# Macro-tiles 1 to 13 rotated without TensorE for the first column group: the split of work, the waits and the corner step that go with it

A Trainium2 kernel in Tile, reviewed for correctness before it was run.

## The reference

~~~python
import numpy as np
def setup_inputs():
    return {
        "x": np.random.randn(8192, 8192).astype(np.float32),
        "k": 1,
    }
def reference(x: np.ndarray, k: int) -> np.ndarray:
    return np.rot90(x, k)
import numpy as _np_drawn
_drawn = setup_inputs
def setup_inputs():
    _np_drawn.random.seed(146725708)
    return _drawn()
~~~

## The kernel before

This version passed the check below.

~~~python
import copy
import concourse.bass as bass
import concourse.tile as tile
from concourse import mybir
P = 128
R = 1024
T = R // P
W = 4096
G = 4
J = W // (G * P)
CH = G * P
F = G * R
SLOTS = T * J - 1
Q = 32
BY_DVE = 3
BY_POOL = 7
LAST_DVE = 6
LAST_POOL = 6
LAST_PE = [0, 1, 3, 5, 7]
BY_PE = [0]
EARLY = range(T + 2)
BOTH = EARLY[-4:]
END = T
H = 2
BUFS = 5
LINE = 1024
OFTEN = 4
FIRST_BUF = [0, 1, 2, 3, 4, 0, 1, 2, 4]
LOAD_BUF = {1: 0, 3: 3, 5: 1, 7: 2}
BACK, AGAIN = 6, 3
LEAD = 8.5
HEAD = 224
def whole_reads(nc):
    for fn in nc.m.functions:
        for block in fn.blocks:
            for n, ins in enumerate(block.instructions):
                if not isinstance(ins, mybir.InstDMACopy):
                    continue
                src = ins.ins[0]
                ap = [list(d) for d in src.ap]
                if len(ap) == 3 and ap[2][0] == 1 and ap[1][0] == ap[2][1]:
                    ap = [ap[0], [1, 1], [1, ap[1][1] * ap[2][1]]]
                    block.instructions[n] = copy.replace(
                        ins,
                        ins=[copy.replace(src, ap=ap)],
                        ant_dge_precooked=False,
                    )
class Rows:
    def __init__(self, x, top, few, cols):
        self.x, self.top, self.few, self.cols = x, top, few, cols
    def at(self, shift):
        if isinstance(shift, int):
            return self.x[self.top + shift : self.top + shift + P, self.cols][self.few, :]
        return self.x[bass.ds(self.top + shift, P), self.cols]
    def key(self):
        return (str(self.few), str(self.cols))
def key_of(v):
    if isinstance(v, bass.AP):
        return (v.tensor.name, v.offset, str(list(v.ap)))
    if isinstance(v, Rows):
        return v.key()
    return str(v)
class Op:
    def __init__(self, name, args, kwargs):
        self.name, self.args, self.kwargs, self.inc = name, args, kwargs, None
    def then_inc(self, sem, n=1):
        assert self.inc is None
        self.inc = (sem, n)
    def key(self):
        if self.name == "wait_ge":
            return (self.name, str(self.args[0]))
        named = sorted((k, key_of(v)) for k, v in self.kwargs.items())
        return (self.name, [key_of(v) for v in self.args], named, str(self.inc))
    def run(self, e, shift=0, value=None):
        if self.name == "wait_ge":
            e.wait_ge(self.args[0], self.args[1] if value is None else value)
            return
        kwargs = {k: v.at(shift) if isinstance(v, Rows) else v for k, v in self.kwargs.items()}
        i = getattr(e, self.name)(*self.args, **kwargs)
        if self.inc:
            i.then_inc(*self.inc)
class Program:
    def __init__(self):
        self.parts, self.now = {}, None
    def part(self, kk):
        self.now = self.parts.setdefault(kk, [])
    def __getattr__(self, name):
        def record(*args, **kwargs):
            op = Op(name, args, kwargs)
            self.now.append(op)
            return op
        return record
    def play(self, nc, e, first=None, times=0):
        span = range(first, first + 2 * times) if times else range(0)
        for kk, ops in self.parts.items():
            if kk not in span:
                for op in ops:
                    op.run(e)
            elif kk == first:
                self.loop(nc, e, first, times)
    def loop(self, nc, e, first, times):
        turns = [
            [op for kk in (first + 2 * i, first + 2 * i + 1) for op in self.parts[kk]]
            for i in range(times)
        ]
        for i, ops in enumerate(turns):
            assert len(ops) == len(turns[0]), (str(e.engine), i, len(ops), len(turns[0]))
            for a, b in zip(ops, turns[0]):
                assert a.key() == b.key(), (str(e.engine), i, a.key(), b.key())
        with nc.Fori(1, times + 1, engines=[e.engine]) as i:
            passed = nc.alloc_semaphore("passed") if e is nc.gpsimd else None
            waited = False
            for ops in zip(*turns):
                op = ops[0]
                if waited and op.name != "wait_ge" and passed is not None:
                    e.sem_inc(passed, 1)
                waited = op.name == "wait_ge"
                if op.name == "wait_ge":
                    n = [o.args[1] for o in ops]
                    step = n[1] - n[0]
                    assert n == [n[0] + k * step for k in range(times)]
                    assert n[0] > 0 and step >= 0
                    op.run(e, value=i * step + (n[0] - step) if step else n[0])
                    continue
                left = [v.top for o in ops for v in o.kwargs.values() if isinstance(v, Rows)]
                if left:
                    step = left[1] - left[0]
                    assert left == [left[0] + k * step for k in range(times)]
                    op.run(e, shift=i * step - step)
                else:
                    op.run(e)
def slot(kk, t, j):
    return t * J + j if kk % 2 == 0 else j * J + t
def kernel_body(tc: tile.TileContext, x: bass.AP, k: bass.AP, out: bass.AP):
    nc = tc.nc
    assert k == 1, f"only k=1 supported, got {k}"
    nc.at_finalize(whole_reads)
    N, M = x.shape
    dt = x.dtype
    macros = [(r0, c0) for r0 in range(0, N, R) for c0 in range(0, M, W)]
    KK = len(macros)
    n_out = KK * J
    n_load = KK * T
    assert T == J
    outs = [(kk, range(T), [j]) for kk in range(KK - 1) for j in range(J)]
    wide = T // END
    for t in range(0, T, END):
        outs.append((KK - 1, range(t, t + END), range(wide)))
    outs += [(KK - 1, range(T), [j]) for j in range(wide, J)]
    assert len(outs) == n_out
    outs = [(*o, [(j, g * P) for j in reversed(o[2]) for g in range(G)]) for o in outs]
    def by_pe(kk):
        if kk == 0:
            return list(range(J))
        if kk == KK - 1:
            return LAST_PE
        return BY_PE if kk < KK - 2 else [*range(0, J, 2), J - 1]
    def mixed(kk, j):
        return j == 0 and 0 < kk < KK - 1
    def whole(kk, t):
        return [j for j in by_pe(kk) if t == T - 1 or not mixed(kk, j)]
    def in_quadrants(kk, t, j):
        return j not in whole(kk, t)
    both = [mixed(kk, js[0]) for kk, _, js, _ in outs]
    moved = [in_quadrants(kk, 0, js[0]) for kk, _, js, _ in outs]
    FIRST = [n_out - J, n_out - J + 1]
    parts, evicted, seen = {}, {}, 0
    for n, (kk, ts, js, blocks) in enumerate(outs):
        if moved[n] and not both[n]:
            continue
        rows = len(ts) * P
        end = len(blocks) * rows
        ends = [F // H, F - CH, F] if kk < KK - 1 else [F // H, end]
        if kk < KK - 1 and js[0] == J - 1:
            ends = [F // H, F // H + rows, F]
        spans = [range(lo, hi, P) for lo, hi in zip([0, *ends], ends)]
        halves = [(i + (kk == KK - 1)) % H for i in range(len(spans))]
        order = [seen + i for i in range(len(spans))]
        if n in FIRST:
            tiles = [range(T // 2), range(T // 2, T)]
            if n == FIRST[0]:
                tiles = [range(T // 2), range(T // 2, T - 1), [T - 1]]
            spans = [[g * rows + t * P for g in range(G) for t in few] for few in tiles]
            halves = [1, 0, 0][: len(spans)]
            order = [seen, seen + 1, seen + 3] if n == FIRST[0] else [seen - 1, seen + 1]
        elif both[n]:
            spans = [[g * rows + (T - 1) * P for g in range(G)]]
        elif kk < KK - 1 and js[0] == 0:
            tiles = [range(T // 2), range(T // 2, T - 1), [T - 1]]
            spans = [[g * rows + t * P for g in range(G) for t in few] for few in tiles]
        parts[n] = []
        for span, h, k in zip(spans, halves, order):
            cols = [
                f
                for f in span
                if kk == KK - 1 or js[0] < J - 1 or ts[f % rows // P] < T - 1
            ]
            parts[n].append((k, h, tuple(cols)))
            evicted[k] = seen
            seen += 1
    def moved_until(n):
        return sum(moved[: n + 1])
    def turned_until(n):
        return sum(len(parts[i]) for i in range(n + 1) if i in parts)
    head = nc.alloc_sbuf_tensor("head", [P, HEAD], dt)
    ident, scratch = head[:, :P], head[:, P : P + 1]
    bufs = [nc.alloc_sbuf_tensor(f"buf{i}", [P, F], dt) for i in range(BUFS)]
    ring = nc.alloc_sbuf_tensor("ring", [P, SLOTS * CH], dt)
    for b in bufs:
        assert nc.lookup_mloc(b).addr % LINE == 0
    psum = nc.alloc_psum_tensor("psum", [P, F], mybir.dt.float32)
    ps = [psum[:, h * F // H : (h + 1) * F // H] for h in range(H)]
    corner = ps[1][:, F // H - CH :]
    s_id = nc.alloc_semaphore("s_id")
    s_land = [nc.alloc_semaphore(f"s_land{i}") for i in range(BUFS)]
    s_store = [nc.alloc_semaphore(f"s_store{i}") for i in range(BUFS)]
    s_rev = nc.alloc_semaphore("s_rev")
    s_half = nc.alloc_semaphore("s_half")
    s_ev = nc.alloc_semaphore("s_ev")
    s_corner = nc.alloc_semaphore("s_corner")
    s_freed = nc.alloc_semaphore("s_freed")
    s_act = nc.alloc_semaphore("s_act")
    s_dve = nc.alloc_semaphore("s_dve")
    s_pool = nc.alloc_semaphore("s_pool")
    def load_buf(m):
        if m < len(FIRST_BUF):
            return FIRST_BUF[m]
        return LOAD_BUF.get(m % T, OFTEN)
    def out_buf(n):
        e = n - (n_out - J)
        if e < 0:
            return load_buf(n + BACK + T if n % 2 else n - AGAIN + BACK + T)
        ends = [load_buf(n_load - 2), load_buf(n_load - 5), load_buf(n_load - 1)]
        ends += [load_buf(n_load - 7), load_buf(n_load - 3)]
        return ends[e % len(ends)]
    def before(n, b):
        return (
            [i for i in range(n_out) if i < n and out_buf(i) == b],
            [m for m in range(n_load) if m - LEAD < n and load_buf(m) == b],
        )
    def once(e):
        seen = {}
        def wait(sem, n):
            if seen.get(sem, 0) < n:
                seen[sem] = n
                e.wait_ge(sem, n)
        return wait
    def room_for(wait, n):
        b = out_buf(n)
        stores, loads = before(n, b)
        if stores and (not loads or stores[-1] > loads[-1] - LEAD):
            wait(s_store[b], 16 * len(stores))
        elif loads:
            taken(wait, loads[-1])
    def taken(wait, m):
        kk, t = divmod(m, T)
        wait(s_rev, max(rev[m, j] for j in range(J)))
        if t == T - 1 and kk < KK - 1:
            wait(s_corner, kk + 1)
    def strides(js, unit):
        for n in range(len(js), 0, -1):
            if len(js) % n:
                continue
            step = js[1] - js[0] if n > 1 else 1
            jump = js[n] - js[0] if n < len(js) else 0
            if js == [js[0] + i * jump + k * step for i in range(len(js) // n) for k in range(n)]:
                return [[jump * unit, len(js) // n]] * (n < len(js)) + [[step * unit, n]]
    def split(js):
        while js:
            n = max(n for n in range(1, len(js) + 1) if strides(js[:n], 1))
            yield js[:n]
            js = js[n:]
    pieces, rev = {}, {}
    done = 0
    for m in range(n_load):
        kk, t = divmod(m, T)
        here = whole(kk, t)
        rest = [j for j in range(J) if j not in here]
        if kk == KK - 1:
            got = [here, rest] if t < T - 1 else [here[:1], here[1:-1], rest, here[-1:]]
        elif t < T - 1:
            got = [here, rest]
        else:
            inner = [j for j in here if 0 < j < J - 1]
            got = [here[:1], [j for j in rest if j < J - 1], [J - 1], inner]
        got = [part for js in got for part in split(js)]
        pieces[m] = got
        for js in got:
            done += 1
            for j in js:
                rev[m, j] = done
    def at(v, first, dims):
        return bass.AP(
            tensor=v.tensor, offset=v[:, first : first + 1].offset, ap=[v.ap[0], *dims]
        )
    def landed(b, js):
        return at(bufs[b][:], (js[0] + 1) * CH - 1, [*strides(js, CH), [-1, CH]])
    def chunk(kk, t, js):
        if (kk, t, js[0]) == (KK - 1, T - 1, J - 1):
            return at(ring[:], 0, [[CH, 1], [1, CH]])
        places = [slot(kk, t, j) for j in js]
        assert max(places) < SLOTS
        return at(ring[:], places[0] * CH, [*strides(places, CH), [1, CH]])
    def moves(n, share):
        kk, ts, (j,), _ = outs[n]
        rows = len(ts) * P
        ends = (0, J - 1) if both[n] else (J - 1,)
        places = [slot(kk, t, j) for t in ts if t < T - 1 or j not in ends]
        ((step, tiles),) = strides(places, CH)
        for a, q in share:
            yield (
                at(
                    bufs[out_buf(n)][q * Q : q * Q + Q, :],
                    a * Q,
                    [[rows, G], [P, tiles], [1, Q]],
                ),
                at(
                    ring[a * Q : a * Q + Q, :],
                    places[0] * CH + q * Q,
                    [[P, G], [step, tiles], [1, Q]],
                ),
            )
    pairs = [(a, q) for a in range(P // Q) for q in range(P // Q)]
    def shares(n):
        d, g = (BY_DVE, BY_POOL) if n < n_out - J else (LAST_DVE, LAST_POOL)
        return pairs[:d], pairs[d : d + g], pairs[d + g :]
    def load(e, m, queue):
        r0, c0 = macros[m // T]
        b = load_buf(m)
        rows = slice(0, P)
        if m in BOTH:
            rows = slice(0 if queue is nc.scalar else 1, P, 2)
        r = r0 + m % T * P
        e.dma_start(
            out=bufs[b][rows, :], in_=Rows(x, r, rows, slice(c0, c0 + W))
        ).then_inc(s_land[b], 16)
    def queues(m):
        if m in BOTH:
            return [nc.scalar, nc.sync]
        return [nc.sync if m in EARLY and m % 2 else nc.scalar]
    def load_in_turn(e, m, queue):
        if queue not in queues(m):
            return
        b = load_buf(m)
        stores, loads = before(m - LEAD, b)
        if stores and stores[-1] > loads[-1] - LEAD:
            e.wait_ge(s_store[b], 16 * len(stores))
        else:
            taken(e.wait_ge, loads[-1])
        load(e, m, queue)
    def landings(m):
        return 16 * sum(1 + (i in BOTH) for i in range(m + 1) if load_buf(i) == load_buf(m))
    def turned_in(n):
        kk, _, (j,), _ = outs[n]
        return rev[kk * T + T - 1 - (j == J - 1 or both[n]), j]
    with tc.tile_critical():
        for m in range(BUFS):
            for e in queues(m):
                program = Program()
                program.part(-1)
                load(program, m, e)
                program.play(nc, e)
    tc.close()
    tc.compile()
    def by_gpsimd(e):
        e.part(-1)
        e.memset(ident, 0.0).then_inc(s_id, 1)
        e.wait_ge(s_id, 1)
        e.affine_select(
            out=ident,
            in_=ident,
            compare_op=mybir.AluOpType.not_equal,
            fill=1.0,
            base=0,
            pattern=[[-1, P]],
            channel_multiplier=1,
        ).then_inc(s_id, 1)
        wait = once(e)
        for n, (kk, _, js, _) in enumerate(outs):
            e.part(kk)
            if moved[n]:
                room_for(wait, n)
                wait(s_rev, turned_in(n))
                share = shares(n)[1]
                for c, (to, of) in enumerate(moves(n, share)):
                    if c == len(share) - 1:
                        wait(s_act, moved_until(n))
                        wait(s_dve, moved_until(n))
                    i = e.tensor_copy(out=to, in_=of)
                i.then_inc(s_pool, 1)
    def by_sync(e):
        e.part(-1)
        wait = once(e)
        for m in EARLY[BUFS:]:
            load_in_turn(e, m, nc.sync)
        for n, (kk, ts, js, blocks) in enumerate(outs):
            r0, c0 = macros[kk]
            rows = len(ts) * P
            b = out_buf(n)
            if moved[n]:
                wait(s_pool, moved_until(n))
            if n in parts:
                wait(s_ev, turned_until(n))
            groups = len(blocks)
            top = M - c0 - js[0] * CH - groups * P
            left = r0 + ts[0] * P
            e.dma_start(
                out=out[top : top + groups * P, left : left + rows].rearrange(
                    "(g m) f -> m g f", m=P
                ),
                in_=bufs[b][:, : groups * rows].rearrange("m (g f) -> m g f", f=rows),
            ).then_inc(s_store[b], 16)
    def by_vector(e):
        wait = once(e)
        for m in range(n_load):
            kk, t = divmod(m, T)
            e.part(kk)
            b = load_buf(m)
            n = m - T
            if n >= 0 and moved[n]:
                room_for(wait, n)
                wait(s_rev, turned_in(n))
                for to, of in moves(n, shares(n)[0]):
                    i = e.tensor_copy(out=to, in_=of)
                i.then_inc(s_dve, 1)
            e.wait_ge(s_land[b], landings(m))
            if n >= 0:
                if moved[n]:
                    e.wait_ge(s_pool, moved_until(n))
                if n in parts:
                    e.wait_ge(s_half, turned_until(n))
            for js in pieces[m]:
                if (m, js[0]) == (n_load - 1, J - 1):
                    e.wait_ge(s_half, turned_until(KK * J - J))
                if kk < KK - 1 and (t, js[0]) == (T - 1, J - 1):
                    wait(s_rev, rev[m, 0])
                    e.tensor_copy(
                        out=at(bufs[b][:], 0, [[CH, 1], [1, CH]]), in_=landed(b, js)
                    ).then_inc(s_rev, 1)
                    continue
                turn = e.transpose if in_quadrants(kk, t, js[0]) else e.tensor_copy
                turn(out=chunk(kk, t, js), in_=landed(b, js)).then_inc(s_rev, 1)
        for n in range(n_out - J, n_out):
            if moved[n]:
                room_for(wait, n)
                wait(s_rev, turned_in(n))
                for to, of in moves(n, shares(n)[0]):
                    i = e.tensor_copy(out=to, in_=of)
                i.then_inc(s_dve, 1)
    def in_turn():
        for n in parts:
            if n == FIRST[0]:
                early, late = parts[n], parts[FIRST[1]]
                yield n, early[:2]
                yield FIRST[1], late[:1]
                yield n, early[2:]
                yield FIRST[1], late[1:]
            elif n != FIRST[1]:
                yield n, parts[n]
    def by_tensor(e):
        e.part(-1)
        wait = once(e)
        e.wait_ge(s_id, 2)
        used = {}
        for n, some in in_turn():
            kk, ts, js, blocks = outs[n]
            e.part(kk)
            rows = len(ts) * P
            order = [(part, f) for part in some for f in part[2]]
            if js[0] == 0 and kk < KK - 1:
                late = parts[n][-1]
                order.sort(key=lambda o: (o[0] == late, o[1] % rows, o[1]))
            last = dict(order)
            for part, f in order:
                _, h, cols = part
                j, off = blocks[f // rows]
                t = ts[f % rows // P]
                if kk < KK - 1 and js[0] == 0 and f == parts[n][-1][2][0]:
                    m = kk * T + T - 1
                    wait(s_rev, rev[m, J - 1])
                    wait(s_freed, kk)
                    for g in range(G):
                        i = e.transpose(
                            corner[:, g * P : g * P + P],
                            bufs[load_buf(m)][:, g * P : g * P + P],
                            ident,
                        )
                    i.then_inc(s_corner, 1)
                if n == KK * J - J and h:
                    wait(s_freed, KK - 1)
                if used.get(h, part) != part:
                    wait(s_ev, evicted[used[h][0]] + 1)
                wait(s_rev, rev[kk * T + t, j])
                if part == parts[n][0] and f == last[part] and n != FIRST[1] and not both[n]:
                    room_for(wait, n)
                to = cols.index(f) * P
                i = e.transpose(
                    ps[h][:, to : to + P],
                    chunk(kk, t, [j])[:, 0, off : off + P],
                    ident,
                )
                if f == last[part]:
                    i.then_inc(s_half, 1)
                    used[h] = part
    def load_behind(n):
        kk, _, js, _ = outs[n]
        if both[n]:
            return len(shares(n)[2])
        if not moved[n]:
            if kk == 0:
                return 1 if n == 1 else None
            return len(parts[n]) - 1 if js[0] == 0 else 0
        return 3 if js[0] > 1 and n - 1 in parts else None
    def by_scalar(e):
        e.part(-1)
        wait = once(e)
        e.wait_ge(s_id, 2)
        e.copy(scratch, ident[:, :1])
        for m in EARLY[BUFS:]:
            load_in_turn(e, m, nc.scalar)
        for n, (kk, ts, js, blocks) in enumerate(outs):
            e.part(kk)
            rows = len(ts) * P
            b = out_buf(n)
            copies = list(moves(n, shares(n)[2])) if moved[n] else []
            steps = copies + parts.get(n, [])
            due = load_behind(n)
            due = len(steps) if due is None else due
            for i, step in enumerate(steps):
                if i == due:
                    load_behind_output(e, n)
                if i == 0:
                    if moved[n] or n == FIRST[1] or (kk < KK - 1 and js[0] == J - 1):
                        room_for(wait, n)
                if kk < KK - 1 and js[0] == J - 1 and i == (1 if copies else 0):
                    e.wait_ge(s_corner, kk + 1)
                    e.copy(
                        at(bufs[b][:], rows - P, [[rows, G], [1, P]]),
                        at(corner, 0, [[P, G], [1, P]]),
                    ).then_inc(s_freed, 1)
                if i < len(copies):
                    to, of = step
                    op = e.copy(to, of)
                    if i == len(copies) - 1:
                        op.then_inc(s_act, 1)
                    continue
                k, h, cols = step
                e.wait_ge(s_half, k + 1)
                run, deep = len(cols) * P, 1
                if cols[-1] - cols[0] >= run:
                    run = P * sum(f // rows == cols[0] // rows for f in cols)
                    deep = len(cols) * P // run
                e.copy(
                    at(bufs[b][:], cols[0], [[rows, deep], [1, run]]),
                    at(ps[h], 0, [[run, deep], [1, run]]),
                ).then_inc(s_ev, 1)
            if due == len(steps):
                load_behind_output(e, n)
    def load_behind_output(e, n):
        m = n + T + 1
        if m not in EARLY and m < n_load:
            load_in_turn(e, m, nc.scalar)
    for e, by, first, times in (
        (nc.sync, by_sync, None, 0),
        (nc.gpsimd, by_gpsimd, 1, 6),
        (nc.vector, by_vector, 2, 6),
        (nc.tensor, by_tensor, 2, 6),
        (nc.scalar, by_scalar, 1, 6),
    ):
        program = Program()
        by(program)
        program.play(nc, e, first, times)
    last = {out_buf(n): n for n in range(n_out)}
    for b in sorted(last, key=last.get):
        nc.sync.wait_ge(s_store[b], 16 * sum(out_buf(n) == b for n in range(n_out)))
_INS = ['x', 'k']
_OUTS = [((8192, 8192), 'float32')]
_NUMBERS = {'k': 1}
def kernel(**inputs):
    import numpy as _np
    import concourse.bacc as _bacc
    import concourse.tile as _tile
    from concourse import mybir as _mybir
    from concourse.bass_utils import run_bass_kernel_spmd as _run
    nc = _bacc.Bacc("TRN2", target_bir_lowering=False, num_devices=1)
    arrays, args = {}, []
    for name in _INS:
        if name in _NUMBERS:
            args.append(_NUMBERS[name])
            continue
        a = _np.ascontiguousarray(inputs[name])
        if a.dtype.kind in "iu":
            a = a.astype(_np.int64)
        arrays[f"in_{name}_dram"] = a
        args.append(nc.dram_tensor(f"in_{name}_dram", a.shape, _mybir.dt.from_np(a.dtype), kind="ExternalInput").ap())
    for i, (shape, dtype) in enumerate(_OUTS):
        dt = _mybir.dt.from_np(_np.dtype(dtype))
        args.append(nc.dram_tensor(f"out_{i}_dram", shape, dt, kind="ExternalOutput").ap())
    with _tile.TileContext(nc) as tc:
        kernel_body(tc, *args)
    r = _run(nc, [arrays], core_ids=[0])
    got = tuple(r.results[0][f"out_{i}_dram"] for i in range(len(_OUTS)))
    return got[0]
~~~

## The change

In macro-tiles 1 to 13 the first column group used to send the blocks of its last row tile through TensorE and PSUM. Now VectorE transposes those blocks in 32x32 quadrants like all the others, and VectorE, GpSimd and ScalarE move them into the output buffer. TensorE keeps only the corner chunk in these macro-tiles, issued through a new helper `turn_corner`. ScalarE gets an explicit wait for the last row tile and issues its next load in the middle of its copies.

~~~diff
--- before.py
+++ after.py
@@ -16,9 +16,9 @@
 BY_POOL = 7
 LAST_DVE = 6
 LAST_POOL = 6
 LAST_PE = [0, 1, 3, 5, 7]
-BY_PE = [0]
+BY_PE = []
 EARLY = range(T + 2)
 BOTH = EARLY[-4:]
 END = T
 H = 2
@@ -155,9 +155,9 @@
         if kk == KK - 1:
             return LAST_PE
         return BY_PE if kk < KK - 2 else [*range(0, J, 2), J - 1]
     def mixed(kk, j):
-        return j == 0 and 0 < kk < KK - 1
+        return j == 0 and kk == KK - 2
     def whole(kk, t):
         return [j for j in by_pe(kk) if t == T - 1 or not mixed(kk, j)]
     def in_quadrants(kk, t, j):
         return j not in whole(kk, t)
@@ -281,9 +281,9 @@
         elif t < T - 1:
             got = [here, rest]
         else:
             inner = [j for j in here if 0 < j < J - 1]
-            got = [here[:1], [j for j in rest if j < J - 1], [J - 1], inner]
+            got = [[0], [j for j in rest if 0 < j < J - 1], [J - 1], inner]
         got = [part for js in got for part in split(js)]
         pieces[m] = got
         for js in got:
             done += 1
@@ -447,46 +447,53 @@
                 for to, of in moves(n, shares(n)[0]):
                     i = e.tensor_copy(out=to, in_=of)
                 i.then_inc(s_dve, 1)
     def in_turn():
-        for n in parts:
-            if n == FIRST[0]:
+        for n in range(n_out):
+            if n not in parts:
+                if outs[n][2][0] == 0:
+                    yield n, []
+            elif n == FIRST[0]:
                 early, late = parts[n], parts[FIRST[1]]
                 yield n, early[:2]
                 yield FIRST[1], late[:1]
                 yield n, early[2:]
                 yield FIRST[1], late[1:]
             elif n != FIRST[1]:
                 yield n, parts[n]
+    def turn_corner(e, wait, kk):
+        m = kk * T + T - 1
+        wait(s_rev, rev[m, J - 1])
+        wait(s_freed, kk)
+        for g in range(G):
+            i = e.transpose(
+                corner[:, g * P : g * P + P],
+                bufs[load_buf(m)][:, g * P : g * P + P],
+                ident,
+            )
+        i.then_inc(s_corner, 1)
     def by_tensor(e):
         e.part(-1)
         wait = once(e)
         e.wait_ge(s_id, 2)
         used = {}
         for n, some in in_turn():
             kk, ts, js, blocks = outs[n]
             e.part(kk)
+            if not some:
+                turn_corner(e, wait, kk)
             rows = len(ts) * P
             order = [(part, f) for part in some for f in part[2]]
-            if js[0] == 0 and kk < KK - 1:
+            if some and js[0] == 0 and kk < KK - 1:
                 late = parts[n][-1]
                 order.sort(key=lambda o: (o[0] == late, o[1] % rows, o[1]))
             last = dict(order)
             for part, f in order:
                 _, h, cols = part
                 j, off = blocks[f // rows]
                 t = ts[f % rows // P]
                 if kk < KK - 1 and js[0] == 0 and f == parts[n][-1][2][0]:
-                    m = kk * T + T - 1
-                    wait(s_rev, rev[m, J - 1])
-                    wait(s_freed, kk)
-                    for g in range(G):
-                        i = e.transpose(
-                            corner[:, g * P : g * P + P],
-                            bufs[load_buf(m)][:, g * P : g * P + P],
-                            ident,
-                        )
-                    i.then_inc(s_corner, 1)
+                    turn_corner(e, wait, kk)
                 if n == KK * J - J and h:
                     wait(s_freed, KK - 1)
                 if used.get(h, part) != part:
                     wait(s_ev, evicted[used[h][0]] + 1)
@@ -509,9 +516,9 @@
         if not moved[n]:
             if kk == 0:
                 return 1 if n == 1 else None
             return len(parts[n]) - 1 if js[0] == 0 else 0
-        return 3 if js[0] > 1 and n - 1 in parts else None
+        return 3 if js[0] == 0 or js[0] > 1 and n - 1 in parts else None
     def by_scalar(e):
         e.part(-1)
         wait = once(e)
         e.wait_ge(s_id, 2)
@@ -531,8 +538,10 @@
                     load_behind_output(e, n)
                 if i == 0:
                     if moved[n] or n == FIRST[1] or (kk < KK - 1 and js[0] == J - 1):
                         room_for(wait, n)
+                    if moved[n] and js[0] == 0:
+                        wait(s_rev, turned_in(n))
                 if kk < KK - 1 and js[0] == J - 1 and i == (1 if copies else 0):
                     e.wait_ge(s_corner, kk + 1)
                     e.copy(
                         at(bufs[b][:], rows - P, [[rows, G], [1, P]]),
~~~

## The check

The check is the build for the chip, then a run in the instruction-level simulator with its race detector on. The run must end, and the outputs must be finite and agree with the reference within bounds. The ways it can end:

A. it passes
B. a data race: two accesses to the same memory (SBUF, PSUM or DRAM) that nothing orders, a PSUM bank conflict among them
C. a semaphore race: a wait that different increments can meet, or an increment or clear that is not ordered with a wait and can change what the wait sees
D. deadlock or hang: instructions wait on each other for ever, whether the build finds the cycle, the simulator stops, or the run times out
E. NaN or inf turns up in an output or on the way
F. wrong values: finite, but they differ from the reference by more than the check allows
G. a read of memory that was never written or still holds another tile's data, or an access out of bounds
H. the build refuses the kernel: no space, an operand or instruction that the hardware rules do not allow, or a check of the builder such as low-precision accumulation
I. the chip stops the program with an error

## The review, before the run

Sizes: KK=16, T=J=8, 128 loads, 128 outputs. For kk 1 to 13 `whole` is now empty, so no output there is in `parts`. `moved` keeps its old value everywhere, so the `s_pool`, `s_dve` and `s_act` counts do not shift.

**ScalarE reads of the ring (least trusted).** ScalarE used to wait on `s_half` for the j=0 part. TensorE reached that part only after `rev[m, J - 1]`, so the wait also covered tile 7 for j=1..6. That edge is gone. The new `wait(s_rev, turned_in(n))` covers only piece [0] of tile 7.
- For j=1, `out_buf` is buffer 2, which is tile 7's own load buffer.
- In `room_for`, the last store there is n-5 and the last load is m=n+6. Since n-5 < n-2.5, it calls `taken(kk*8+7)`.
- That waits for the largest `rev` of tile 7 and for `s_corner >= kk+1`.
- The j=1..6 copies are therefore ordered after the [1..6] transpose, and j=7 reads only t<=6.

**Other readers at j=0.** `both` is false, so `turned_in` is `rev[kk*8+7, 0]`, and GpSimd waits for it. VectorE skips the wait through `once`, because it already waited for that value before the corner copy. `moves` takes 8 places with one stride, as j=1 does.

**Ring reuse.** Chunk (7,0) sits in slot 56 for even kk and slot 7 for odd kk. Tile 0 of the next macro-tile overwrites it after `s_pool >= moved_until(kk*8)`. GpSimd's last copy waits on `s_act` and `s_dve`, so all three readers are covered. The dropped `s_half` wait protected only TensorE's read, which no longer exists.

**Pieces.** Tile 7 gives [0], [1..6], [7] for kk 1 to 13, three as before, so every `rev` value is unchanged. For kk=0 and kk=14 the new list equals the old. The [0] piece now uses `transpose` on a [128,1,512] pattern, a whole number of 32x32 blocks.

**Corner.** `in_turn` yields `n, []` only for kk 1 to 13; every other slice has at least one part, so `not some` means corner only.
- VectorE's corner copy waits for `rev[m, 0]` before overwriting columns 0..511.
- TensorE waits for `rev[m, J - 1]` and `s_freed >= kk`.
- ScalarE waits for `s_corner >= kk+1`, copies, and increments `s_freed`.
- Output j=1 enters buffer 2 only after `s_corner`.
- Bank 7 belongs to the corner; the h=1 parts of kk 0 and 14 fill at most 1536 columns, banks 4 to 6.

**Part counts.** Macro 0 has parts 0..23, and n=112 is part 24. There `used[0]` is part 23, so TensorE waits for `s_ev >= 24`, which macro 0 supplies. ScalarE waits for `s_half >= 25`, which is the 25th increment. Later indices all move by the same 13.

**Output buffer and store.** All 16 quadrant pairs over 8 tiles fill buffer 3. Sync's store waits on `s_pool` alone, which implies the other two engines. Next use of buffer 3 waits on `s_store[3]`.

**Loads and hangs.** With `due` 3, load (kk+1)*8+1 waits for the store of j=6 of kk-1, all of whose producers come earlier. ScalarE's new wait needs VectorE through piece [0] of tile 7. That needs load kk*8+7, issued at n=kk*8-2, and `s_pool` for output kk*8-1, whose ScalarE copies are already issued. At kk=1 it needs `s_half >= 24`, from n=7, also behind ScalarE. No cycle.

**Hardware loops.** TensorE has a part for every kk 2 to 13: two waits and four transposes, with steps 20 for `s_rev` and 2 for `s_freed` per turn, starting above 0. On ScalarE, `rev[kk*8+7, 0]` exceeds the previously seen `rev` of tile kk*8+5, so the wait is emitted in every turn, kk=1 included. GpSimd and VectorE keep equal op lists. The builder's length, key and step assertions hold.

**Values.** These are fp32 copies and transposes, with no arithmetic to lose precision.

Chances: A 88, B 4, C 1, D 3, E 0.5, F 1.5, G 0.5, H 1.5, I 0.
Forecast: A

## The result

The version passed the check. It also gave the right result on a Trainium2 chip.

## An earlier try

An earlier version of this change failed with a data race:

~~~text
RaceCondition: Single-core race (core 0)
WRITE(ring) without proper synchronization with prior op READ(ring) which is Activation instruction #41, but this WRITE is only synchronized with Activation instructions through #37.
Prior Instruction I-1955 : ACT TensorCopy wait:S[s_store3]>=R[Activation_tmp_1952] out=[dt.float32@buf3_set+262208:[[4096, 32], [128, 32], [1, 32]]] in=[dt.float32@ring_set+2064448:[[32256, 32], [128, 4], [512, 8], [1, 32]]] 
Current Instruction I-837 : DVE StreamTranspose wait:S[s_half]>=24 out=[dt.float32@ring_set+3584:[[32256, 128], [1, 512]]] in=[dt.float32@buf2_set+511:[[4096, 128], [-1, 512]]]  update:S[s_rev]++1
~~~

From that version to this one:

~~~diff
--- before.py
+++ after.py
@@ -539,6 +539,8 @@
                 if i == 0:
                     if moved[n] or n == FIRST[1] or (kk < KK - 1 and js[0] == J - 1):
                         room_for(wait, n)
+                    if moved[n] and js[0] == 0:
+                        wait(s_rev, turned_in(n))
                 if kk < KK - 1 and js[0] == J - 1 and i == (1 if copies else 0):
                     e.wait_ge(s_corner, kk + 1)
                     e.copy(
~~~

## Which parts matter

Each of these was run through the same check:

- the change without its part at lines 479 to 488 (from `m = kk * T + T - 1`) of the kernel before: passed the check
- the change without its part at lines 513 to 535 (from `return 3 if js[0] > 1 and n - 1 in parts else None`) of the kernel before: failed with a data race ("RaceCondition: Single-core race (core 0) / WRITE(ring) without proper synchronization with prior op READ(ring) which is Activation instruction #41, but this WRITE is only synchronized with Activation instructions through #37. / Prior Instruction I-1955 : ACT TensorCopy wait:S[s_store3]>=R[Activation_tmp_1952] out=[dt.float32@buf3_set+262208:[[4096, 32], [128, 32], [1, 32]]] in=[dt.float32@ring_set+2064448:[[32256, 32], [128, 4], [512, 8], [1, 32]]] ")

## Why

**The deciding place: ScalarE's copies for column group 0 in macro-tiles 1 to 13.** In the kernel before, `mixed` kept tile 7 out of these copies. They read tiles 0 to 6, and TensorE handled tile 7 behind `s_half`.

What ordered tiles 0 to 6 was a load wait. Before output n=8, ScalarE issues load 16 into buffer 4, and `taken` makes it wait for every piece of load 14, which is tile 6 of macro-tile 1. Nothing in that chain reaches tile 7.

After the change `moves` covers eight tiles. `room_for` does not help at n=8. Buffer 3 last held output 5 and load 11, and 5 > 2.5, so it waits only for `s_store[3]`.

The earlier try shows what follows. Its report can be decoded with numbers:
- The ACT read at ring+2064448 is 64*32256 + 64. That is pair (2, 2), the first of ScalarE's share, over eight slots of stride 512 from slot 0.
- The DVE write at ring+3584 is slot 7. It reads `buf2` from element 511 and waits for `s_half` at 24, which is load 15: tile 7, j=0 of macro-tile 1.

ScalarE therefore read slot 7 with nothing ordering it after VectorE's transpose. By `slot`, slot 7 then holds tile 0, j=7 of macro-tile 0. The detector named the later write, but the missing edge is from that write to the read.

The added lines supply it:

`if moved[n] and js[0] == 0:`
`wait(s_rev, turned_in(n))`

For kk 1 to 13 `turned_in` is `rev[kk * 8 + 7, 0]`. VectorE raises `s_rev` piece by piece in program order, so this value also covers tiles 0 to 6. The earlier try differs from this version by these two lines alone. Leaving out the group that holds them, together with the new `load_behind` return, gives the same race.

**Later column groups.** At j=1 the output goes to buffer 2, where load 15 is newer than output 4. `room_for` then calls `taken(15)`, which waits for the largest `rev` of tile 7 and for `s_corner`. That covers the ScalarE copies of j=1 to 6. If `out_buf` sent j=1 elsewhere, the same hole could open there; not run.

**Reuse of ring slots.** VectorE overwrites the slots of a moved output after `e.wait_ge(s_pool, moved_until(n))`. GpSimd's last copy waits for `s_act` and `s_dve` first, so one count stands for all three readers.

**The corner.** `yield n, []` keeps one visit per macro-tile for TensorE, and `if not some:` issues the four corner transposes. Without that visit ScalarE's `e.wait_ge(s_corner, kk + 1)` would have no increment to meet it; not run. Restoring the inline code in place of the `turn_corner` call in the column loop passed, so that part is a rewrite with the same effect.

**Unsettled.** No run has the new wait without `3 if js[0] == 0`, so the evidence does not show whether the earlier load position matters. The earlier try had it and still raced, so it does not repair the order. The `[[0], ...]` piece list was not left out on its own either.

## On a chip

The result states that this version also gave the right result on a Trainium2 chip, so its values were right at least there. A right result does not by itself show that every pair of accesses is ordered; that rests on the waits in the code and the race detector's pass.

## The review in hindsight

The forecast was right. The deciding step was the first one: "That edge is gone. The new `wait(s_rev, turned_in(n))` covers only piece [0] of tile 7." It named ScalarE's ring reads as the place to trust least, and the earlier try failed exactly there.

It did not stop at the new wait. It asked what then ordered j=1 to 6, and closed that with `room_for`, buffer 2 and `taken(kk*8+7)`, worked out in numbers that hold.

One gap did no harm. The review rightly names `s_half` as an edge lost for j=1 to 6, but it does not say what ordered j=0 before the change: there ScalarE's copies came before that wait in `steps`. Tiles 0 to 6 were ordered by the wait of the load issued just before, which reaches only tile 6. Saying so would have shown why the new wait is necessary at j=0, and not only that it is enough.

## What to carry to other kernels

When work moves from one engine to another, list every reader of the data again and find the wait that now orders each of them. A wait that served the old path may have been carrying the order for a neighbour. A wait for a free output buffer or for a load may cover the input only up to some tile, so count which tile it reaches before widening a read. When a race report names a write after a read, check whether the read was meant to come second; here the repair was to make the reader wait.
